# A change to a kernel

A Trainium2 kernel in Tile. Each change is traced through the code before it is run; then its result is given, and at the end why.

## The inputs

From the reference program:

~~~python
D_MODEL = 1024
BATCH = 1
SEQ = 1024
DEPTH = 1
GRID_W = 64
CTX_LEN = 256
RET_HEADS = 4
RET_DK = 128
RET_DV = 128
RET_CHUNK = 128
GLA_HEADS = 4
GLA_DK = 64
GLA_DV = 128
GLA_RANK = 16
GLA_TAU = 16.0
GLA_CHUNK = 64
RET_WIDTH = RET_HEADS * RET_DV
GLA_WIDTH = GLA_HEADS * GLA_DV
D_MIX = RET_WIDTH + GLA_WIDTH
D_FF = 2816
N_MOD = 9
ROPE_BASE = 10000.0
EPS = 1e-6
IN_WIDTHS = (RET_HEADS * RET_DK, RET_HEADS * RET_DK, RET_WIDTH, RET_WIDTH,
             GLA_HEADS * GLA_DK, GLA_HEADS * GLA_DK, GLA_WIDTH, GLA_WIDTH, GLA_RANK, GLA_RANK)
IN_COLS = sum(IN_WIDTHS)
IN_SPLITS = tuple(int(v) for v in np.cumsum(IN_WIDTHS)[:-1])
kernel_name = "hybrid_retention_gla_macaron_dit"
~~~

The reference program's inputs, by name, type and shape:

~~~text
x: float32 [1, 1024, 1024]
c: float32 [1, 1024]
ctx: float32 [1, 256, 1024]
c_ctx: float32 [1024]
ada_w: float32 [1, 1024, 9216]
ada_b: float32 [1, 9216]
norm1_w: float32 [1, 1024]
ffn1_w1: float32 [1, 1024, 2816]
ffn1_w3: float32 [1, 1024, 2816]
ffn1_w2: float32 [1, 2816, 1024]
norm2_w: float32 [1, 1024]
w_in: float32 [1, 1024, 3616]
ret_decay_f: float32 [1, 4]
ret_decay_b: float32 [1, 4]
ret_norm_w: float32 [1, 512]
gla_gate_w_f: float32 [1, 16, 256]
gla_gate_b_f: float32 [1, 256]
gla_gate_w_b: float32 [1, 16, 256]
gla_gate_b_b: float32 [1, 256]
gla_norm_w: float32 [1, 512]
w_out: float32 [1, 1024, 1024]
norm3_w: float32 [1, 1024]
ffn2_w1: float32 [1, 1024, 2816]
ffn2_w3: float32 [1, 1024, 2816]
ffn2_w2: float32 [1, 2816, 1024]
final_norm_w: float32 [1024]
~~~

## The kernel

This version passes the check below. Parts that the changes do not touch are left out, as marked.

~~~python
from contextlib import ExitStack
import numpy as np
import concourse.bass as bass
import concourse.tile as tile
from concourse import mybir
from concourse._compat import with_exitstack
F32 = mybir.dt.float32
F32R = mybir.dt.float32r
AF = mybir.ActivationFunctionType
ALU = mybir.AluOpType
PSUM = bass.MemoryType.PSUM
P = 128
D = 1024
KD = D // P
DFF = 2816
NF = DFF // P
LAT = 1024
CTX = 256
EPS = 1e-6
TGS = ((0, 512), (512, 512), (1024, 256))
ALLTG = (0, 1, 2)
LATTG = (0, 1)
class Trunk:
    def __init__(self, ctx, tc, I, out):
        self.tc, self.nc, self.I, self.out = tc, tc.nc, I, out
        self.ctx = ctx
        self.uid = 0
        self.cp = ctx.enter_context(tc.tile_pool(name="cp", bufs=1))
        self.hp = ctx.enter_context(tc.tile_pool(name="hp", bufs=1))
        self.mixd = self.nc.dram_tensor("mixd", (D, LAT), F32, kind="Internal").ap()
        self.xd = self.nc.dram_tensor("xd", (D, LAT), F32, kind="Internal").ap()
        for n, s in (("cgk", (256, CTX)), ("crk", (512, CTX)), ("cgv", (CTX, 512)), ("crv", (CTX, 512)), ("s0g", (4, P, P)),
                     ("s0r", (4, P, 2, P))):
            setattr(self, n, self.nc.dram_tensor(n, s, F32, kind="Internal").ap())
    def n(self, base):
        self.uid += 1
        return f"{base}_{self.uid}"
    def tile(self, pool, shape, dtype, tag, bufs=1):
        return pool.tile(shape, dtype, tag=tag, name=self.n(tag), bufs=bufs)
    def split(self, src, hi, lo, eng=None):
        nc = self.nc
        nc.scalar.activation(hi, src, AF.Copy)
        (eng or nc.vector).tensor_tensor(out=lo, in0=src, in1=hi.bitcast(F32), op=ALU.subtract)
    def load_w(self, src, pool=None, eng=None):
        nc = self.nc
        wc, nraw, nw = self.ring
        n = src.shape[1]
        raw = self.tile(self.wp, [P, wc], F32, "raw", nraw)[:, :n]
        hi = self.tile(pool or self.wp, [P, wc], F32R, "whi", 1 if pool else nw)[:, :n]
        lo = self.tile(pool or self.wp, [P, wc], F32R, "wlo", 1 if pool else nw)[:, :n]
        with self.tc.high_priority(offset=0 if eng else WPRI):
            nc.sync.dma_start(raw, src)
            self.split(raw, hi, lo, eng)
        return hi, lo
    def mm3(self, ps, wa, xa, start, stop):
        nc = self.nc
        nc.tensor.matmul(ps, wa[0], xa[0], start=start, stop=False)
        nc.tensor.matmul(ps, wa[0], xa[1], start=False, stop=False)
        nc.tensor.matmul(ps, wa[1], xa[0], start=False, stop=stop)
    def consts(self, cond):
        nc, I, cp = self.nc, self.I, self.cp
        self.cols = self.tile(cp, [P, I["cols"].shape[1]], F32, "cols")
        nc.sync.dma_start(self.cols, I["cols"])
        cond()
        self.ones = self.tile(cp, [P, P], F32, "ones")
        nc.vector.memset(self.ones, 1.0)
        self.mhalf = self.tile(cp, [P, 8], F32, "mhalf")
        nc.vector.memset(self.mhalf, -0.5)
        self.ident = self.tile(cp, [P, P], F32, "ident")
    def cond(self):
        self.mod = [self.tile(self.cp, [P, 72], F32, "modl"), self.tile(self.cp, [P, 40], F32, "modc")]
        self.cs = [self.cond_row("c")]
    def cond_row(self, name):
        nc = self.nc
        t = self.tile(self.dp, [P, D], F32, "cond" + name)
        for o in (0, 512):
            nc.sync.dma_start(t[:, o:o + 512], self.I[name][:, o:o + 512].broadcast_to([P, 512]))
            nc.scalar.activation(t[:, o:o + 512], t[:, o:o + 512], AF.Silu)
        return t
    def mod_col(self, j, ctxs, pool=None):
        nc = self.nc
        hs = []
        q = 512 if pool is None else D
        for o in range(0, D, q):
            t = self.tile(self.dp, [P, 512], F32, "ada", 3) if pool is None else self.tile(pool, [P, D], F32, "ada", 2)
            nc.sync.dma_start(t, self.I["adaT"][j, :, o:o + q])
            hs.append((o, t))
        w = {1: "norm1_w", 4: "norm2_w", 7: "norm3_w"}.get(j // 8)
        for s in ctxs:
            m = self.mod[s][:, j:j + 1]
            for o, t in hs:
                junk = self.tile(self.dp, [P, 512], mybir.dt.bfloat16, "junk", 1) if pool is None else t
                nc.vector.tensor_tensor_reduce(out=junk, in0=t, in1=self.cs[s][:, o:o + q], scale=1.0,
                                               scalar=m if o else self.col("ada_b")[:, j:j + 1],
                                               op0=ALU.mult, op1=ALU.add, accum_out=m)
            if w:
                nc.vector.tensor_scalar(out=m, in0=m, scalar1=1.0, scalar2=self.col(w)[:, j % 8:j % 8 + 1],
                                        op0=ALU.add, op1=ALU.mult)
            elif j // 8 in (2, 8):
                nc.vector.tensor_scalar(out=m, in0=m, scalar1=0.5, scalar2=None, op0=ALU.mult)
    def mcol(self, m, s=0):
        return self.mod[s][:, 8 * m:8 * m + 8]
    def col(self, name):
        o, n = COLS[name]
        return self.cols[:, o:o + n]
    def scr(self, pool, tag, bufs=2):
        if self.small:
            return self.tile(pool, [P, CTX], F32, {"nacc": "ghi2", "nrb": "ghi2"}.get(tag, "glo2"), 2)
        return self.tile(pool, [P, 512], F32, tag, bufs)
    def rstd(self, xk, n, pool, eng=None, one=False):
        nc = self.nc
        nb = n // P
        acc = self.scr(pool, "nacc", 1)
        for k in range(KD):
            if k == 0:
                nc.scalar.activation(acc[:, :n], xk[k], AF.Square)
            else:
                sq = self.scr(pool, "nsq")
                nc.scalar.activation(sq[:, :n], xk[k], AF.Square)
                (eng or nc.vector).tensor_tensor(out=acc[:, :n], in0=acc[:, :n], in1=sq[:, :n], op=ALU.add)
        ps = self.psN()
        for b in range(nb):
            nc.tensor.matmul(ps[:, b:b + 1], acc[:, b * P:(b + 1) * P], self.ones[:, 0:1], start=True, stop=True)
        r = self.tile(pool, [P, 8], F32, "nr", 2)
        nc.vector.tensor_scalar(out=r[:, :nb], in0=ps[:, :nb], scalar1=1.0 / D, scalar2=EPS, op0=ALU.mult, op1=ALU.add)
        nc.gpsimd.tensor_tensor(out=r[:, :nb], in0=r[:, :nb], in1=self.mhalf[:, :nb], op=ALU.pow)
        pr = ps if one else self.psN()
        for b in range(nb):
            dg = self.tile(pool, [P, P], F32, "ndiag", 1 if self.small else 2)
            nc.vector.tensor_scalar(out=dg, in0=self.ident, scalar1=r[:, b:b + 1], scalar2=None, op0=ALU.mult)
            nc.tensor.matmul(pr[:, b * P:(b + 1) * P], self.ones, dg, start=True, stop=True)
        rb = self.scr(pool, "nrb")
        nc.scalar.copy(rb[:, :n], pr[:, :n])
        return rb[:, :n]
    def norm_k(self, tg, k, a, b, rb, pool):
        nc = self.nc
        n = TGS[tg][1]
        t = self.scr(pool, "nt")[:, :n]
        hi, lo = self.h[tg][k]
        nc.vector.scalar_tensor_tensor(out=t, in0=self.x[tg][k], scalar=a[:, k:k + 1], in1=rb, op0=ALU.mult, op1=ALU.mult)
        nc.scalar.activation(hi, t, AF.Identity, bias=b[:, k:k + 1])
        nc.vector.scalar_tensor_tensor(out=lo, in0=t, scalar=b[:, k:k + 1], in1=hi.bitcast(F32), op0=ALU.add,
                                       op1=ALU.subtract)
    def norm_mod(self, tg, a, b, pool):
        rb = self.rstd(self.x[tg], TGS[tg][1], pool)
        for k in range(KD):
            self.norm_k(tg, k, a, b, rb, pool)
    def alloc_h(self, tgs, pool):
        for tg in tgs:
            n = TGS[tg][1]
            self.h[tg] = [(self.tile(pool, [P, n], F32R, f"hh{tg}{k}"), self.tile(pool, [P, n], F32R, f"hl{tg}{k}"))
                          for k in range(KD)]
    def ffn(self, w1, w3, w2, gates, tgs, last, pool, ws, first, between=None, done=None, after=None, prep=None, tick=None):
        nc, I = self.nc, self.I
        g = {}
        def s1(ps, tg):
            n = TGS[tg][1]
            s = self.tile(pool, [P, 512], F32, "silu", 3)
            nc.scalar.activation(s[:, :n], ps[:, :n], AF.Silu)
            return s
        def s3(ps, s, f, tg):
            n = TGS[tg][1]
            nc.vector.tensor_tensor(out=s[:, :n], in0=s[:, :n], in1=ps[:, :n], op=ALU.mult)
            hi = self.tile(pool, [P, n], F32R, f"ghi{tg}", 2)
            lo = self.tile(pool, [P, n], F32R, f"glo{tg}", 2)
            self.split(s[:, :n], hi, lo)
            g[f, tg] = (hi, lo)
        def Y(fs, order, after=None):
            w = [self.load_w(I[w2][f]) for f in fs]
            for tg, o, n in order:
                for m in range(KD):
                    ps = self.psB()
                    for i, f in enumerate(fs):
                        self.mm3(ps[:, :n], [t[:, m * P:(m + 1) * P] for t in w[i]], [t[:, o:o + n] for t in g[f, tg]],
                                 i == 0, i == len(fs) - 1)
                    x = self.x[tg][m][:, o:o + n]
                    nc.vector.scalar_tensor_tensor(out=x, in0=ps[:, :n], scalar=gates[int(tg == 2)][:, m:m + 1],
# ... lines 178 to 182 left out
        def H(w, tg):
            ps = self.psB() if tg == 2 else self.psA()
            self.proj(w, tg, ps)
            return ps
        def pair(f, tgs):
            w = self.load_w(I[w1][f])
            ss = {tg: s1(H(w, tg), tg) for tg in tgs}
            w = self.load_w(I[w3][f])
            for tg in tgs:
                s3(H(w, tg), ss[tg], f, tg)
        rng = lambda tgs: [(tg, 0, TGS[tg][1]) for tg in tgs]
        def first_k(pss, ids, tg, k):
            for i in ids:
                self.mm3(pss[i], self.wslice(ws[i], k), self.h[tg][k], k == 0, k == KD - 1)
        for tg in first:
            pss = [self.psB() if tg else self.psA() for _ in range(4)]
# ... lines 199 to 211 left out
        for f in range(2, NF, 2):
            w = self.load_w(I[w1][f])
            ss = {tg: s1(H(w, tg), tg) for tg in cur}
            if f > 2 and prev:
                Y(prev, rng(cur))
            w = self.load_w(I[w3][f])
            for tg in cur:
                s3(H(w, tg), ss[tg], f, tg)
            if between:
                between(f)
            if f == 2:
                Y(prev, rng(cur))
# ... lines 224 to 236 left out
    def first_w(self, w1, w3, pool, eng=None):
        I = self.I
        return [self.load_w(I[n][f], pool if (n, f) == (w3, 1) else None, eng) for f in range(2) for n in (w1, w3)]
    def load_x(self, pools, tgs, ks=tuple(range(KD))):
        nc, I = self.nc, self.I
        for tg in tgs:
            o, n = TGS[tg]
            self.x.setdefault(tg, [])
            for k in ks:
                t = self.tile(pools[tg], [P, n], F32, f"x{tg}{k}")
                src = I["xT"][k * P:(k + 1) * P, o:o + n] if tg < 2 else I["ctxT"][k * P:(k + 1) * P, :]
                nc.sync.dma_start(t, src)
                self.x[tg].append(t)
    def pe_order(self):
        return self.tc.manual_schedule(engines={mybir.EngineType.PE})
    def lg_setup(self):
        nc, I, cp = self.nc, self.I, self.cp2
        x = self.tile(cp, [P, 8], F32, "lgx")
        nc.sync.dma_start(x, I["decay"].broadcast_to([P, 8]))
        e = self.tile(cp, [P, 8], F32, "lge")
        nc.vector.memset(e, float(np.e))
        u = self.tile(cp, [P, 8], F32, "lgu")
        nc.vector.tensor_scalar(out=u, in0=x, scalar1=-1.0, scalar2=None, op0=ALU.mult)
        nc.vector.tensor_tensor(out=u, in0=u, in1=x, op=ALU.min)
        nc.gpsimd.tensor_tensor(out=u, in0=e, in1=u, op=ALU.pow)
        t = self.tile(cp, [P, 8], F32, "lgt")
        nc.vector.tensor_scalar(out=t, in0=u, scalar1=2.0, scalar2=None, op0=ALU.add)
# ... lines 264 to 270 left out
        nc.vector.tensor_tensor(out=e, in0=e, in1=u, op=ALU.mult)
        nc.vector.tensor_scalar(out=x, in0=x, scalar1=0.0, scalar2=None, op0=ALU.min)
        nc.vector.scalar_tensor_tensor(out=x, in0=e, scalar=-2.0, in1=x, op0=ALU.mult, op1=ALU.add)
        self.lg = x
        self.kd = {}
        for i, (nm, s, pos) in enumerate((("f", 0, 2), ("f0", 0, 3), ("b", 4, 0), ("b1", 4, 1))):
            t = self.tile(cp, [P, 4], F32, "kd" + nm)
# ... lines 278 to 281 left out
        self.cdec = self.tile(cp, [P, 8], F32, "cdec")
        nc.scalar.activation(self.cdec, x, AF.Exp, scale=float(P))
    def mix_setup(self):
        nc, I, cp = self.nc, self.I, self.cp2
        self.tab = self.tile(cp, [P, POSC + 4], F32, "tab")
        nc.sync.dma_start(self.tab, I["tab"])
        self.lg_setup()
        self.wg = self.tile(cp, [64, 4 * P], F32, "wg")
# ... lines 290 to 294 left out
        self.p89Tc = self.tile(cp, [32, CTX], F32, "p89Tc")
        self.p89T = {}
    def masks(self, pool):
        nc = self.nc
        self.msk = {}
        for i, h in enumerate((2, 4, 8, 16)):
            t = self.tile(pool, [P, P], F32, "mskf", 1)
            nc.sync.dma_start(t, self.I["lvlmask"][i])
            m = self.tile(pool, [P, P], mybir.dt.uint8, f"msk{h}")
# ... lines 304 to 306 left out
        for h in (1, 2, 4, 8, 16):
            self.zq[h] = [self.tile(pool, [P, 512], F32, f"z{n}{h}") for n in "qk"]
            for t in self.zq[h]:
                nc.gpsimd.memset(t, 0.0)
    def wslice(self, w, k):
        return [t[:, k * P:(k + 1) * P] for t in w]
    def proj(self, w, tg, ps, ks=tuple(range(KD))):
        n = TGS[tg][1]
        for k in ks:
            self.mm3(ps[:, :n], self.wslice(w, k), self.h[tg][k], k == ks[0], k == ks[-1])
    def load_v(self, pr, gla, tgs):
        if gla and pr == 0 and tgs == (2,):
            src, per, width = self.I["wgv0c"], 3, 288
        elif gla and pr == 0:
            src, per, width = self.I["wgv0"], 4, 288
        else:
            src, per, width = (self.I["wgv1"] if gla else self.I["wrv"][pr]), 4, 256
        ws = [self.load_w(src[i]) for i in range(src.shape[0])]
        return lambda k: [t[:, (k % per) * width:(k % per + 1) * width] for t in ws[k // per]], width
    def proj_v(self, pr, gla, tgs, vt, pool, dst=None):
        nc = self.nc
        wk, width = self.load_v(pr, gla, tgs)
        for tg in tgs:
# ... lines 330 to 332 left out
            for c in range(n // P):
                ps = self.psA()
                for k in range(KD):
                    hh = [t[:, c * P:(c + 1) * P] for t in self.h[tg][k]]
                    self.mm3(ps[:, :width], hh, wk(k), k == 0, k == KD - 1)
                if dst is None:
                    nc.scalar.copy(vt[:, 4 * tg + c, :], ps[:, :256])
                else:
                    t = self.tile(pool, [P, 512], F32, "silu", 3)[:, :256]
                    nc.scalar.copy(t, ps[:, :256])
                    nc.sync.dma_start(dst[c * P:(c + 1) * P, pr * 256:(pr + 1) * 256], t)
                if width > 256:
                    r = self.tile(pool, [P, 32], F32, "p89", 2)
                    nc.scalar.copy(r, ps[:, 256:288])
                    nc.tensor.transpose(pT[:32, c * P:(c + 1) * P], r, self.ident)
            if width > 256:
                if tg == 2:
                    nc.scalar.copy(self.p89Tc, pT[:32, :n])
                else:
                    if tg == 0:
                        t = self.tile(pool, [64, n], F32, "p89T", 1)
                    self.p89T[tg] = t[32 * tg:32 * tg + 32]
                    nc.scalar.copy(self.p89T[tg], pT[:32, :n])
    def psA(self):
        return self.tile(self.pp, [P, 512], F32, "psa", 4)
    def psB(self):
        return self.tile(self.pp, [P, 512], F32, "psb", 4)
    def dup(self, dst, src, u, n):
        nc = self.nc
        s = src[64 * u:64 * u + 64, :n]
        nc.sync.dma_start(dst[0:64, :n], s)
        nc.sync.dma_start(dst[64:128, :n], s)
    def gates(self, h, p89T, n, pool, step, X, wo=0):
# ... lines 366 to 370 left out
        nc.scalar.activation(a[:, :n], zp[:, :n], AF.Abs, bias=bias)
        nc.vector.tensor_scalar(out=gm[:, :n], in0=zp[:, :n], scalar1=bias, scalar2=0.0, op0=ALU.add, op1=ALU.min)
        nc.scalar.activation(a[:, :n], a[:, :n], AF.Exp, scale=-1.0)
        nc.scalar.activation(a[:, :n], a[:, :n], AF.Ln, bias=1.0)
        nc.vector.tensor_tensor(out=gm[:, :n], in0=gm[:, :n], in1=a[:, :n], op=ALU.subtract)
        for o in range(0, n, P):
            nc.vector.tensor_tensor_scan(X[:, o:o + P], self.ones, gm[:, o:o + P], X[:, o - 1:o] if o % step else 0.0,
                                         ALU.mult, ALU.add)
        return gm
    def ctx_gla(self, h, pool):
        nc = self.nc
# ... lines 382 to 387 left out
        X, E = self.t2(pool)[:, :n], self.t2(pool)[:, :n]
        gm = self.gates(h, self.p89Tc, n, pool, CTX, X)
        T = self.tile(pool, [P, 1], F32, "cT", 2)
        nc.vector.tensor_scalar(out=T, in0=X[:, n - 1:n], scalar1=1.0 / 16, scalar2=None, op0=ALU.mult)
        nc.vector.tensor_tensor(out=X[64:128], in0=X[64:128], in1=gm[64:128, :n], op=ALU.subtract)
        nc.scalar.activation(E[0:64], X[0:64], AF.Exp, bias=T[0:64], scale=-1.0 / 16)
        nc.scalar.activation(E[64:128], X[64:128], AF.Exp, scale=1.0 / 16)
        nc.vector.tensor_tensor(out=E, in0=E, in1=kd, op=ALU.mult)
        pt = self.psB()
# ... lines 397 to 427 left out
    def ctx_k(self, pool):
        nc, I = self.nc, self.I
        def feat(src, dst):
            w = self.load_w(src)
            ps = self.psB()
            self.proj(w, 2, ps)
            t = self.tile(pool, [P, 512], F32, "silu", 3)
            nc.scalar.copy(t[:, :CTX], ps[:, :CTX])
            nc.sync.dma_start(dst, t[:, :CTX])
# ... lines 437 to 440 left out
    def ctx_v(self, pool):
        for pr in range(2):
            self.proj_v(pr, True, (2,), None, pool, self.cgv)
        for pr in range(2):
            self.proj_v(pr, False, (2,), None, pool, self.crv)
    def t2(self, pool):
        return self.tile(pool, [P, 512], F32, "t2", NT2)
    def gate_proj(self, wsrc, pool):
        nc = self.nc
        w = self.load_w(wsrc)
        out = []
        for tg in LATTG:
            ps = self.psA()
            self.proj(w, tg, ps)
            t = self.tile(pool, [P, 512], F32, "sg", 4)
            nc.scalar.activation(t, ps, AF.Silu)
            out.append(t)
        return out
    def finish(self, on, tg, wcol, sg, hb, pool):
        nc = self.nc
# ... lines 461 to 463 left out
        if sg is None:
            t = self.tile(pool, [P, 512], F32, "qk", 8)
            nc.scalar.activation(t, pt, AF.Copy, scale=wcol)
            self.late[hb, tg] = t
        else:
            mx = self.t2(pool)
            nc.vector.scalar_tensor_tensor(out=mx, in0=pt, scalar=wcol, in1=sg[tg], op0=ALU.mult, op1=ALU.mult)
            nc.sync.dma_start(self.mixd[hb * P:(hb + 1) * P, tg * 512:(tg + 1) * 512], mx)
    def pow_half(self, r, ss, scale):
        nc = self.nc
        n = r.shape[1]
        nc.vector.tensor_scalar(out=r, in0=ss, scalar1=scale, scalar2=EPS, op0=ALU.mult, op1=ALU.add)
        nc.gpsimd.tensor_tensor(out=r, in0=r, in1=self.mhalf[:, :n], op=ALU.pow)
    def gla_proj_pair(self, pr, pool):
        nc, I = self.nc, self.I
        vt = self.tile(pool, [P, 8, 256], F32, "vt", 2)
        self.proj_v(pr, True, LATTG, vt, pool)
        qk = []
        for nm in ("wgq", "wgk"):
            w = self.load_w(I[nm][pr])
            for tg in LATTG:
                ps = self.psA()
                self.proj(w, tg, ps)
                t = self.tile(pool, [P, 512], F32, "qk", 8)
                nc.scalar.activation(t, ps, AF.Copy, scale=0.125 if nm == "wgq" else 1.0)
                qk.append(t)
        return vt, qk[:2], qk[2:]
    def ret_proj(self, h, pool):
        nc, I = self.nc, self.I
        out = {}
        ws = [self.load_w(I[nm][h]) for nm in ("wrq", "wrk")]
        for tg in LATTG:
            rope = self.tile(pool, [P, 2, 512], F32, "rope", 1)
            nc.sync.dma_start(rope, I["rope"][:, :, tg * 512:(tg + 1) * 512])
            for i in range(2):
                ps = self.psA()
                self.proj(ws[i], tg, ps)
                raw = self.tile(pool, [P, 512], F32, "rq", 1)
                nc.scalar.activation(raw, ps, AF.Copy, scale=1.0 if i else float(P) ** -0.5)
                sw = self.tile(pool, [P, 512], F32, "rs", 1)
                for a in range(4):
                    nc.sync.dma_start(sw[32 * a:32 * a + 32], raw[32 * (a ^ 1):32 * (a ^ 1) + 32])
                t = self.tile(pool, [P, 512], F32, "qk", 8)
# ... lines 507 to 509 left out
                out[i, tg] = t
        return [out[0, tg] for tg in LATTG], [out[1, tg] for tg in LATTG]
    def gla_gates(self, h, tg, pool):
        nc = self.nc
        L = self.tile(pool, [P, 512], F32, "L", 2)
# ... lines 515 to 519 left out
        g = self.t2(pool)
        nc.vector.tensor_scalar(out=g, in0=zp, scalar1=bias, scalar2=0.0, op0=ALU.add, op1=ALU.min)
        nc.scalar.activation(a, a, AF.Exp, scale=-1.0)
        nc.scalar.activation(a, a, AF.Ln, bias=1.0)
        nc.vector.tensor_tensor(out=g, in0=g, in1=a, op=ALU.subtract)
        src, o, n = g, 0, 256
        while n >= 4:
            v = src.rearrange("p (n t) -> p n t", t=2)
            nc.gpsimd.tensor_tensor(out=L[:, o:o + n], in0=v[:, :, 0], in1=v[:, :, 1], op=ALU.add)
            src, o, n = L[:, o:o + n], o + n, n // 2
        nc.scalar.activation(g, g, AF.Exp, scale=1.0 / 16)
        nc.scalar.activation(L[:, :508], L[:, :508], AF.Exp, scale=1.0 / 16)
        return g, L
    def gla_mix(self, h, vt, qp, kp, sg, pool):
        nc = self.nc
# ... lines 535 to 539 left out
        for tg in LATTG:
            A[tg], B[tg] = self.tile(pool, [P, 512], F32, f"A{tg}"), self.tile(pool, [P, 512], F32, f"B{tg}")
# ... lines 542 to 544 left out
        for hs in (1, 2, 4, 8, 16, 32, 64):
            blk = lambda t: t.rearrange("p (n t) -> p n t", t=2 * hs)
            lo, hi = slice(0, hs), slice(hs, 2 * hs)
            for tg in LATTG:
                a, bb = A[tg], B[tg]
                if hs <= 16:
                    ql, kl = self.zq[hs]
                    if hs == 1:
                        nc.scalar.activation(blk(ql)[f, :, lo], blk(a)[f, :, lo], AF.Copy, scale=2.0)
                        nc.scalar.activation(blk(ql)[b, :, hi], blk(bb)[b, :, hi], AF.Copy, scale=2.0)
                        nc.vector.tensor_tensor(out=a[f], in0=a[f], in1=g[tg][f], op=ALU.mult)
                        nc.gpsimd.tensor_tensor(out=bb[b], in0=bb[b], in1=g[tg][b], op=ALU.mult)
                    nc.vector.tensor_copy(blk(ql)[f, :, hi], blk(a)[f, :, hi])
                    nc.scalar.copy(blk(ql)[b, :, lo], blk(bb)[b, :, lo])
# ... lines 559 to 561 left out
                    for c in range(4):
                        s = slice(c * P, (c + 1) * P)
                        nc.tensor.matmul(ps[:, s], kl[:, s], ql[:, s], start=True, stop=True)
                    if hs == 16:
                        big[tg] = ps
                    elif hs == 1:
                        sc[tg] = self.tile(pool, [P, 512], F32, "sc", 2)
                        nc.scalar.copy(sc[tg], ps)
                    else:
                        nc.vector.copy_predicated(c3(sc[tg]), self.msk[hs].unsqueeze(1).to_broadcast([P, 4, P]), c3(ps))
                else:
                    for o in range(0, 512, 2 * hs):
                        r = o % P
                        l, m, e = slice(o, o + hs), slice(o + hs, o + 2 * hs), o + 2 * hs
                        nc.tensor.matmul(big[tg][r:r + hs, m], bb[f, l], a[f, m], start=True, stop=True)
                        nc.tensor.matmul(big[tg][r + hs:r + 2 * hs, l], a[b, m], bb[b, l], start=True, stop=True)
                if hs == 1:
                    e = g[tg]
                else:
                    o = 512 - 1024 // hs
                    e = L[tg][:, o:o + 512 // hs]
                e = e.rearrange("p (n t) -> p n t", t=2)
                bc = lambda i: e[:, :, i:i + 1].to_broadcast([P, 256 // hs, hs])
                nc.vector.tensor_tensor(out=blk(a)[:, :, hi], in0=blk(a)[:, :, hi], in1=bc(0), op=ALU.mult)
                nc.gpsimd.tensor_tensor(out=blk(bb)[:, :, lo], in0=blk(bb)[:, :, lo], in1=bc(1), op=ALU.mult)
        S = self.tile(pool, [P, 16, P], F32, "S", 1)
        nc.sync.dma_start(S[f, 0, :], self.s0g[h, f, :])
        nc.sync.dma_start(S[b, 7, :], self.s0g[h, b, :])
        psU = []
        for tg in LATTG:
# ... lines 592 to 602 left out
            for c in range(4):
                nc.tensor.matmul(pu[:, c * P:(c + 1) * P], kt[:, c * P:(c + 1) * P],
                                 vt[:, 4 * tg + c, u * P:(u + 1) * P], start=True, stop=True)
            psU.append(pu)
        U = lambda sl, c: psU[c // 4][sl, (c % 4) * P:(c % 4 + 1) * P]
        eT = lambda sl, c: L[c // 4][sl, 504 + c % 4:505 + c % 4]
# ... lines 609 to 612 left out
        for tg in LATTG:
# ... lines 614 to 621 left out
            ss = self.tile(pool, [P, 4], F32, "ss", 2)
            nc.vector.tensor_reduce(out=ss, in_=c3(sq), axis=mybir.AxisListType.X, op=ALU.add)
            r = self.tile(pool, [P, 4], F32, "rr", 2)
            self.pow_half(r, ss, 1.0 / P)
            on = self.t2(pool)
            for c in range(4):
                s = slice(c * P, (c + 1) * P)
                nc.scalar.activation(on[:, s], po[:, s], AF.Copy, scale=r[:, c:c + 1])
            self.finish(on, tg, self.col("gla_norm_w")[:, h:h + 1], sg, 4 + h, pool)
    def ret_mix(self, h, vt, q, k, sg, pool):
# ... lines 632 to 634 left out
        dec = self.tile(pool, [P, 4, P], F32, "dec", 1)
        lf, lb = self.lg[:, h:h + 1], self.lg[:, 4 + h:5 + h]
        for i, l in ((0, lf), (1, lb), (2, lf), (3, lb)):
            nc.scalar.activation(dec[:, i, :], tab(i), AF.Exp, scale=l)
        nc.vector.tensor_tensor(out=dec[:, 0, :], in0=dec[:, 0, :], in1=tab(4), op=ALU.mult)
        nc.vector.tensor_tensor(out=dec[:, 1, :], in0=dec[:, 1, :], in1=tab(5), op=ALU.mult)
        nc.vector.tensor_tensor(out=dec[:, 0, :], in0=dec[:, 0, :], in1=dec[:, 1, :], op=ALU.add)
        S = self.tile(pool, [P, 16, P], F32, "S", 1).rearrange("p (d c) e -> p d c e", d=2)
# ... lines 643 to 645 left out
        for tg in LATTG:
# ... lines 647 to 650 left out
            nc.scalar.copy(t, pt)
            kt.append(t)
        for d, tg in ((0, 0), (1, 1), (0, 1), (1, 0)):
            vd = self.t2(pool)
# ... lines 655 to 668 left out
        for tg in LATTG:
# ... lines 670 to 677 left out
            for d in range(2):
                t = self.t2(pool)
                nc.vector.tensor_tensor(out=c3(t), in0=c3(q[tg]), in1=dec[:, 2 + d:3 + d, :].to_broadcast([P, 4, P]),
                                        op=ALU.mult)
                qf.append(t)
            po = self.psB()
            with self.pe_order():
# ... lines 685 to 689 left out
            st = self.tile(pool, [P, 4, 6], F32, "bst", 2)
            mv = self.tile(pool, [P, 4, 2], F32, "bmv", 2)
# ... lines 692 to 695 left out
            r = self.tile(pool, [P, 4], F32, "rr", 2)
# ... lines 697 to 703 left out
    def lat_phase(self, pool):
        nc, I = self.nc, self.I
# ... lines 706 to 708 left out
        def gla_in(pr):
            gp[pr] = self.gla_proj_pair(pr, pool)
        def gla(h):
            sg = self.gate_proj(I["wgg"][h], pool)
            self.gla_mix(h, *gp[h // 2], sg, pool)
        def ret_in(pr):
            rv[pr] = self.tile(pool, [P, 8, 256], F32, "vt", 2)
            self.proj_v(pr, False, LATTG, rv[pr], pool)
        def ret(h, gate=True):
            q, k = self.ret_proj(h, pool)
            sg = self.gate_proj(I["wrg"][h], pool) if gate else None
            self.ret_mix(h, rv[h // 2], q, k, sg, pool)
        gla_in(0)
        for h in range(4):
            self.ctx_gla(h, pool)
        for h in range(4):
            self.ctx_ret(h, pool)
        gla(0)
        ret_in(0)
        ret(0)
        gla(1)
        ret(1)
        gla_in(1)
        gla(2)
        gla(3)
        ret_in(1)
        ret(2, False)
        ret(3, False)
        self.late_sg = {h: self.gate_proj(I["wrg"][h], pool) for h in (2, 3)}
    def dump(self, tiles):
        for tg in LATTG:
            o, n = TGS[tg]
            for k in range(KD):
                self.nc.sync.dma_start(self.out[k * P:(k + 1) * P, o:o + n], tiles[tg][k])
    def mixed_in(self, pool):
        nc = self.nc
        for tg in LATTG:
            for k in KORD:
                if (k, tg) in self.late:
                    raw = self.late[k, tg]
                    nc.vector.tensor_tensor(out=raw, in0=raw, in1=self.late_sg[k][tg], op=ALU.mult)
                else:
                    raw = self.tile(self.wp, [P, self.ring[0]], F32, "raw", self.ring[1])[:, :512]
                    nc.sync.dma_start(raw, self.mixd[k * P:(k + 1) * P, tg * 512:(tg + 1) * 512])
                self.split(raw, *self.h[tg][k])
    def mixed_out(self, gcol, after):
        nc, I = self.nc, self.I
        for tg in LATTG:
            for m in range(KD):
                w = self.load_w(I["wo"][m])
                ps = self.psA()
                self.proj(w, tg, ps, KORD)
                x = self.x[tg][m]
                nc.vector.scalar_tensor_tensor(out=x, in0=ps, scalar=gcol[:, m:m + 1], in1=x, op0=ALU.mult, op1=ALU.add)
            after(tg)
    def final(self, tg, o, n, pool):
        nc = self.nc
        xs = [t[:, o:o + n] for t in self.x[tg]]
        rb = self.rstd(xs, n, pool)
        c = tg * 512 + o
        for k in range(KD):
            t = self.tile(pool, [P, 512], F32, "no", 8)
            nc.vector.scalar_tensor_tensor(out=t[:, :n], in0=xs[k], scalar=self.col("final_norm_w")[:, k:k + 1],
                                           in1=rb, op0=ALU.mult, op1=ALU.mult)
            nc.sync.dma_start(self.out[k * P:(k + 1) * P, c:c + n], t[:, :n])
    def run(self, stop=None):
        nc, tc = self.nc, self.tc
        S = {}
        def opn(name, side="left"):
            S[name] = tc.tile_pool(name=name, bufs=1, reuse_waits="tile", side=side)
            return S[name].__enter__()
        def cls(name):
            S[name].__exit__(None, None, None)
        self.small = False
        self.pp = self.ctx.enter_context(self.tc.tile_pool(name="pp", bufs=1, space=PSUM, reuse_waits="tile"))
        self.wp, self.ring = opn("wp"), (D, 3, 3)
        xp = opn("xp", "right")
        self.dp = opn("dp", "right")
        self.consts(lambda: self.cond())
        self.x, self.h = {}, {}
        f1w = opn("f1w")
        I = self.I
        f1 = opn("f1")
        n1 = opn("n1")
        self.psN = self.psB
        for k in range(2):
            self.mod_col(8 + k, (0,))
            self.mod_col(k, (0,), n1)
        self.load_x((xp, xp, None), (0,))
        nc.sync.dma_start(self.ident, self.I["ident"])
        self.alloc_h((0, 1), self.hp)
        ws = []
        rb = {}
        def prep(tg, k):
            if k < 0:
                if tg == 0:
                    rb[0] = self.rstd(self.x[0], 512, n1)
                return
            if tg == 0 and k > 1:
                self.mod_col(8 + k, (0,), n1)
                self.mod_col(k, (0,), n1)
            self.norm_k(tg, k, self.mcol(1), self.mcol(0), rb[tg], n1)
            if tg == 0 and k < 3:
                for n, f in ((("w11", 0), ("w13", 0)), (("w11", 1),), (("w13", 1),))[k]:
                    ws.append(self.load_w(I[n][f], f1w if (n, f) == ("w13", 1) else None, nc.gpsimd))
            if tg == 0 and 2 <= k < 6:
                self.load_x((xp, xp, None), (1,), (2 * k - 4, 2 * k - 3))
            if tg == 0 and k == 5:
                rb[1] = self.rstd(self.x[1], 512, n1)
            if tg == 0 and k == KD - 1:
                self.cs.append(self.cond_row("c_ctx"))
        todo = [(8 * m + k, (0,)) for m in (2,) for k in range(KD)]
        todo += [(8 * m + k, (1,)) for k in range(KD) for m in (1, 0)]
        todo += [(16 + k, (1,)) for k in range(KD)]
        todo += [(8 * m + k, (0, 1) if m < 5 else (0,)) for m in (4, 3, 5, 7, 6, 8) for k in range(KD)]
        todo.reverse()
        def between(f):
            for _ in range(min(BETW.get(f, BETW[0]), len(todo))):
                with tc.high_priority(offset=-LOWPRI):
                    self.mod_col(*todo.pop())
            if f == CTXF:
                cls("n1")
                self.hc = opn("hc")
                self.load_x((None, None, self.hc), (2,))
                self.alloc_h((2,), self.hc)
                self.small = True
                self.psN = self.psB
                self.norm_mod(2, self.mcol(1, 1), self.mcol(0, 1), f1)
                self.psN = self.psA
                self.small = False
        count = [0]
        def tick():
            count[0] += 1
            if len(todo) <= TTHR and todo and count[0] % TICK == 0:
                with tc.high_priority(offset=-LOWPRI2):
                    self.mod_col(*todo.pop())
        def done():
            cls("dp")
            self.n2 = opn("n2", "right")
        def after(tg, o, n):
            s = int(tg == 2)
            self.alloc_h((tg,), self.hc if s else self.hp)
            if tg == 1:
                self.ctx_k(f1)
            self.norm_mod(tg, self.mcol(4, s), self.mcol(3, s), self.n2)
            for k in range(KD if not s else 0):
                c = TGS[tg][0]
                nc.sync.dma_start(self.xd[k * P:(k + 1) * P, c:c + n], self.x[tg][k])
        last = [(2, 0, 256), (0, 0, 512), (1, 0, 512)]
        self.ffn("w11", "w13", "w12", [self.mcol(2, 0), self.mcol(2, 1)], ALLTG, last, f1, ws, LATTG, between, done,
                 after, prep, tick)
        cls("n2"), cls("xp")
        self.cp2 = opn("cp2", "right")
        self.mix_setup()
        self.ctx_v(f1)
        cls("hc"), cls("f1"), cls("f1w"), cls("wp")
        self.wp, self.ring = opn("wp"), (1152, 2, 2)
        mx = opn("mx")
        self.lat_phase(mx)
        self.alloc_h((0, 1), self.hp)
        self.mixed_in(mx)
        cls("mx"), cls("wp"), cls("cp2")
        self.wp, self.ring = opn("wp"), (D, 3, 3)
        xp = opn("xp")
        self.x = {}
        for tg in LATTG:
            o, n = TGS[tg]
            self.x[tg] = [self.tile(xp, [P, n], F32, f"x{tg}{k}") for k in range(KD)]
            for k in range(KD):
                nc.sync.dma_start(self.x[tg][k], self.xd[k * P:(k + 1) * P, o:o + n])
        n3 = opn("n3")
        self.psN = self.psB
        self.mixed_out(self.mcol(5), lambda tg: (self.alloc_h((tg,), self.hp),
                                                 self.norm_mod(tg, self.mcol(7), self.mcol(6), n3)))
        f2w = opn("f2w")
        ws = self.first_w("w21", "w23", f2w)
        f2 = opn("f2")
        self.psN = self.psA
        last = [(0, 0, 512), (1, 0, 256), (1, 256, 256)]
        self.ffn("w21", "w23", "w22", [self.mcol(8)], LATTG, last, f2, ws, LATTG,
                 after=lambda tg, o, n: self.final(tg, o, n, n3))
        cls("f2"), cls("f2w"), cls("n3"), cls("xp"), cls("wp")
NT2 = 5
POSC = 6 * P
WPRI = 200
LOWPRI = 600
CTXF = 2
BETW = {2: 32, 0: 6}
TICK = 3
LOWPRI2 = 0
TTHR = 0
KORD = (0, 4, 1, 5, 6, 7, 2, 3)
COLS = {}
_o = 0
for _n, _w in (("ada_b", 72), ("norm1_w", 8), ("norm2_w", 8), ("norm3_w", 8), ("final_norm_w", 8),
               ("ret_norm_w", 4), ("gla_norm_w", 4), ("gla_b", 4)):
    COLS[_n] = (_o, _w)
    _o += _w
@with_exitstack
def trunk(ctx, tc, I, out, stop=None):
    Trunk(ctx, tc, I, out).run(stop)
def layout(inputs):
    g = {k: np.ascontiguousarray(v) for k, v in inputs.items()}
    c = np.ascontiguousarray
    A = {}
    A["xT"] = c(g["x"][0].T)
    A["ctxT"] = c(g["ctx"][0].T)
    A["c"] = c(g["c"].reshape(1, D))
    A["c_ctx"] = c(g["c_ctx"].reshape(1, D))
    A["adaT"] = c(g["ada_w"][0].T).reshape(72, P, D)
    def cols(v):
        return v.reshape(-1, P).T
    bf, bb = (g[f"gla_gate_b_{d}"][0].reshape(4, 64) for d in "fb")
    g["gla_b"] = np.concatenate([bf, bb], axis=1)
    A["cols"] = c(np.concatenate([cols(g[n].reshape(-1)) for n in COLS], axis=1))
    for i in (1, 2):
        for j in (1, 3):
            w = g[f"ffn{i}_w{j}"][0].reshape(KD, P, NF, P).transpose(2, 1, 0, 3)
            A[f"w{i}{j}"] = c(w).reshape(NF, P, D)
        A[f"w{i}2"] = g[f"ffn{i}_w2"][0].reshape(NF, P, D)
    w = g["w_in"][0]
    parts = np.split(w, np.cumsum([512] * 4 + [256] * 2 + [512] * 2), axis=1)
    def chunks(m):
        return c(m.reshape(KD, P, -1, P).transpose(2, 1, 0, 3)).reshape(-1, P, D)
    for nm, i in (("wrq", 0), ("wrk", 1), ("wrg", 3), ("wgq", 4), ("wgk", 5), ("wgg", 7)):
        A[nm] = chunks(parts[i])
    def vpack(m, per):
        kk = -(-KD // per)
        m = m.reshape(KD, P, m.shape[1])
        m = np.concatenate([m, np.zeros((kk * per - KD,) + m.shape[1:], m.dtype)], axis=0)
        m = m.reshape(kk, per, P, -1).transpose(0, 2, 1, 3).reshape(kk, P, -1)
        return c(m)
    A["wrv"] = np.stack([vpack(parts[2][:, i * 256:(i + 1) * 256], 4) for i in range(2)])
    A["wgv0"] = vpack(np.concatenate([parts[6][:, :256], parts[8]], axis=1), 4)
    A["wgv0c"] = vpack(np.concatenate([parts[6][:, :256], parts[8]], axis=1), 3)
    A["wgv1"] = vpack(parts[6][:, 256:], 4)
    A["wo"] = chunks(g["w_out"][0])
    A["wgf"], A["wgb"] = g["gla_gate_w_f"][0], g["gla_gate_w_b"][0]
    A["decay"] = c(np.concatenate([g["ret_decay_f"][0], g["ret_decay_b"][0]])).reshape(1, 8)
    j, i = np.arange(P)[:, None], np.arange(P)[None, :]
    full = np.ones((P, 1))
    A["tab"] = c(np.concatenate([np.maximum(i - j, 0), np.maximum(j - i, 0), full * (i + 1), full * (P - i),
                                 i >= j, j >= i, j, j + P, P - 1 - j, 2 * P - 1 - j], axis=1).astype(np.float32))
    lv = [(i // (2 * h) == j // (2 * h)) & (i // h != j // h) for h in (2, 4, 8)] + [i // 16 != j // 16]
    A["lvlmask"] = c(np.stack(lv).astype(np.float32))
    tok = np.arange(LAT)
    d = np.arange(P)
    fr = (10000.0 ** (-np.arange(32) / 32)).astype(np.float32)[d % 32]
    pos = np.where(d[:, None] < 64, tok[None, :] // 64, tok[None, :] % 64).astype(np.float32)
    ang = (pos * fr[:, None]).astype(np.float64)
    sgn = np.where(d % 64 < 32, -1.0, 1.0)[:, None]
    A["rope"] = c(np.stack([np.cos(ang), np.sin(ang) * sgn], axis=1).astype(np.float32))
    A["ident"] = np.eye(P, dtype=np.float32)
    return A
def kernel(**inputs):
    import concourse.bacc as bacc
    from concourse.bass_utils import run_bass_kernel_spmd
    nc = bacc.Bacc("TRN2", target_bir_lowering=False, num_devices=1)
    arrays = layout(inputs)
    I = {k: nc.dram_tensor(f"in_{k}", v.shape, F32, kind="ExternalInput").ap() for k, v in arrays.items()}
    out = nc.dram_tensor("out_xT", (D, LAT), F32, kind="ExternalOutput").ap()
    with tile.TileContext(nc) as tc:
        trunk(tc, I, out)
    r = run_bass_kernel_spmd(nc, [{f"in_{k}": v for k, v in arrays.items()}], core_ids=[0])
    return np.ascontiguousarray(r.results[0]["out_xT"].T).reshape(1, LAT, D)
~~~

## The check

Each version is built for the chip and then run in the instruction-level simulator with its race detector on. The run must end, and the outputs must be finite and agree with the reference within bounds. A version can fail by a data race, a semaphore race, a deadlock, NaN or inf, wrong values, a read of memory that it has not written, or a refusal by the build. The simulator fills memory that was never written with NaN and refuses most reads of bytes that still belong to an earlier tile. Tile gives a tile its slot at its first write; tiles of one tag take their slots in the order in which the code first writes them, while other ready work may be reordered; a deadlock over slots is found when the kernel is built.

## Change 1, to the kernel above

~~~diff
--- before.py
+++ after.py
@@ -70,6 +70,8 @@
     def cond(self):
         self.mod = [self.tile(self.cp, [P, 72], F32, "modl"), self.tile(self.cp, [P, 40], F32, "modc")]
         self.cs = [self.cond_row("c")]
+        self.junk = self.tile(self.dp, [P, D], mybir.dt.bfloat16, "junk")
+        self.ada = 0
     def cond_row(self, name):
         nc = self.nc
         t = self.tile(self.dp, [P, D], F32, "cond" + name)
@@ -77,20 +79,26 @@
             nc.sync.dma_start(t[:, o:o + 512], self.I[name][:, o:o + 512].broadcast_to([P, 512]))
             nc.scalar.activation(t[:, o:o + 512], t[:, o:o + 512], AF.Silu)
         return t
+    def ada_tile(self):
+        self.ada += 1
+        i = self.ada % 3
+        if i == 0:
+            return self.tile(self.dp, [P, D], F32, "ada")
+        return self.tile(self.f1w, [P, D], F32R, "whi" if i == 1 else "wlo").bitcast(F32)
     def mod_col(self, j, ctxs, pool=None):
         nc = self.nc
-        hs = []
-        q = 512 if pool is None else D
-        for o in range(0, D, q):
-            t = self.tile(self.dp, [P, 512], F32, "ada", 3) if pool is None else self.tile(pool, [P, D], F32, "ada", 2)
-            nc.sync.dma_start(t, self.I["adaT"][j, :, o:o + q])
-            hs.append((o, t))
+        if pool is None:
+            t, hs = self.ada_tile(), (0,)
+        else:
+            t, hs = self.tile(pool, [P, D], F32, "ada", 2), (0, 512) if j % 8 < 2 else (0,)
+        q = D // len(hs)
+        for o in hs:
+            nc.sync.dma_start(t[:, o:o + q], self.I["adaT"][j, :, o:o + q])
         w = {1: "norm1_w", 4: "norm2_w", 7: "norm3_w"}.get(j // 8)
         for s in ctxs:
             m = self.mod[s][:, j:j + 1]
-            for o, t in hs:
-                junk = self.tile(self.dp, [P, 512], mybir.dt.bfloat16, "junk", 1) if pool is None else t
-                nc.vector.tensor_tensor_reduce(out=junk, in0=t, in1=self.cs[s][:, o:o + q], scale=1.0,
+            for o in hs:
+                nc.vector.tensor_tensor_reduce(out=self.junk[:, :q], in0=t[:, o:o + q], in1=self.cs[s][:, o:o + q], scale=1.0,
                                                scalar=m if o else self.col("ada_b")[:, j:j + 1],
                                                op0=ALU.mult, op1=ALU.add, accum_out=m)
             if w:
@@ -786,13 +794,13 @@
         self.dp = opn("dp", "right")
         self.consts(lambda: self.cond())
         self.x, self.h = {}, {}
-        f1w = opn("f1w")
+        self.f1w = opn("f1w")
         I = self.I
         f1 = opn("f1")
         n1 = opn("n1")
         self.psN = self.psB
         for k in range(2):
-            self.mod_col(8 + k, (0,))
+            self.mod_col(8 + k, (0,), n1)
             self.mod_col(k, (0,), n1)
         self.load_x((xp, xp, None), (0,))
         nc.sync.dma_start(self.ident, self.I["ident"])
@@ -810,7 +818,7 @@
             self.norm_k(tg, k, self.mcol(1), self.mcol(0), rb[tg], n1)
             if tg == 0 and k < 3:
                 for n, f in ((("w11", 0), ("w13", 0)), (("w11", 1),), (("w13", 1),))[k]:
-                    ws.append(self.load_w(I[n][f], f1w if (n, f) == ("w13", 1) else None, nc.gpsimd))
+                    ws.append(self.load_w(I[n][f], self.f1w if (n, f) == ("w13", 1) else None, nc.gpsimd))
             if tg == 0 and 2 <= k < 6:
                 self.load_x((xp, xp, None), (1,), (2 * k - 4, 2 * k - 3))
             if tg == 0 and k == 5:
@@ -822,10 +830,12 @@
         todo += [(16 + k, (1,)) for k in range(KD)]
         todo += [(8 * m + k, (0, 1) if m < 5 else (0,)) for m in (4, 3, 5, 7, 6, 8) for k in range(KD)]
         todo.reverse()
-        def between(f):
-            for _ in range(min(BETW.get(f, BETW[0]), len(todo))):
+        def mods(n):
+            for _ in range(min(n, len(todo))):
                 with tc.high_priority(offset=-LOWPRI):
                     self.mod_col(*todo.pop())
+        def between(f):
+            mods(BETW.get(f, BETW[0]))
             if f == CTXF:
                 cls("n1")
                 self.hc = opn("hc")
@@ -836,6 +846,7 @@
                 self.norm_mod(2, self.mcol(1, 1), self.mcol(0, 1), f1)
                 self.psN = self.psA
                 self.small = False
+                mods(8)
         count = [0]
         def tick():
             count[0] += 1
@@ -893,7 +904,7 @@
 WPRI = 200
 LOWPRI = 600
 CTXF = 2
-BETW = {2: 32, 0: 6}
+BETW = {2: 24, 0: 6}
 TICK = 3
 LOWPRI2 = 0
 TTHR = 0
~~~

### Trace

1. The hunks in order.
- `cond` adds `self.junk`, [P, 1024] bf16 in `dp`, and the counter `self.ada = 0`.
- `ada_tile` is new. It rotates over three one-slot homes: `dp` tag "ada" (F32), and `f1w` tags "whi" and "wlo" (F32R, bitcast to F32).
- `mod_col` now uses one [P, 1024] tile per call, with one or two column pieces, and every reduce writes `self.junk[:, :q]`.
- `run` renames `f1w` to `self.f1w`. The first four modulation columns all use `n1`.
- `prep` passes `self.f1w` to `load_w`.
- `mods(n)` is split out of `between`, with `mods(8)` added after the context norm; `BETW[2]` goes from 32 to 24.

2. Names before use. `self.dp = opn("dp", "right")` precedes `self.consts(lambda: self.cond())`, so the junk tile has its pool. `self.f1w = opn("f1w")` precedes every `mod_col` call, and `ada_tile` is reached only from `mods` and `tick`. The expression `t, hs = self.tile(...), (0, 512) if j % 8 < 2 else (0,)` parses as a tile and a conditional tuple. No name is read before it is set.

3. Arithmetic of one column. For j = 8 with `n1`: hs = (0, 512), q = 512. The DMAs fill t[:, 0:512] and t[:, 512:1024]. The first reduce starts from `ada_b[:, 8]` and leaves its sum in m; the second takes `scalar=m` and adds columns 512 to 1023. For j = 10 in `prep`: j % 8 = 2, hs = (0,), q = 1024, one DMA and one reduce starting from `ada_b`. For j = 16 with pool None: the same single pass. Every byte of t that is read has been written, and `self.cs[s]` is 1024 wide. The sums cover the same 1024 products; only the grouping changes.

4. Is the reduce still legal with bf16 output? Its operands are one bf16 output and fp32 SBUF inputs, with `accum_out=m` in an fp32 tile. The sum goes to m, and nobody reads junk. Both tensor inputs start at partition 0, so the Trainium skill's warning about Vector inputs in different quadrants is not met. In the two-piece case the second instruction reads the m written by the first. The Vector engine page warns that a same-engine read after write needs a wait; Tile tracks `scalar=m` against `accum_out=m` and emits it.

5. Shared junk. One tile is now written by all columns, formerly `t` itself in the `n1` case. All writers are on VectorE and Tile records write after write. There are no readers, so an overwritten value does no harm.

6. Space. `dp` held two condition rows (8192 bytes), three 2048-byte ada tiles and a 1024-byte junk: 15360 bytes. It now holds 8192 + 4096 + 2048 = 14336. In `f1w` the tags keep [P, 1024] at 4 bytes with one slot, since `wc` is D = 1024. `n1` "ada" already had two [P, 1024] slots. Nothing grows.

7. Does borrowing `f1w` overwrite live weights? `load_w` puts w13 of f = 1 there in `prep(0, 2)`: `pool or self.wp`, one slot each for "whi" and "wlo". The first `ada_tile` gives i = 1, hence "whi"; the second "wlo"; the third `dp`. Tile gives the slot to the ada tile only after the release of the weight tile, which depends on all its accessors. The printed accessors are the split and `first_k` with `self.wslice(ws[i], k)`, in the block before `for f in range(2, NF, 2)`. The first `mods` is in `between(2)`, later in the code.

8. Could a later read of ws[3] close a slot cycle? That would need a use of `ws` traced after `between(2)`. Lines 199 to 211 and 224 to 236 of `ffn` are left out. In the printed loop body only `self.load_w` results are used, and `pair(f, tgs)` loads its own weights. The three-slot `wp` ring also has to give up the earlier entries of `ws` for the loads at f = 2. Nothing printed shows a late use; this remains the residual doubt.

9. Rotation over trips. Call 1 whi, call 2 wlo, call 3 dp, call 4 whi, which waits for the reduces of call 1. Those need the DMA, `cs` and `ada_b`, and the earlier reduces that write junk. With ctxs (0, 1) both reduces of a call read the same t before release. Call 80: 80 % 3 = 2, wlo. All are traced at one low priority, in code order, and no other tile uses these tags after the weights. No cycle appears.

10. The dtype view. `.bitcast(F32)` on a whole F32R tile already occurs for h in `norm_k`. The DMA copies fp32 to an fp32 view, so it does not cast, which the DMA page reserves to GpSimd. The reduce reads the fp32 view; no matmul reads an ada tile, so unrounded bytes never reach a float32r operand.

11. Was the reduction to 24 enough for the context norm? `todo` pops 8 entries of m = 2 for the latent, then 16 entries (1 and 0 per k) for the context: exactly 24. `norm_mod(2, self.mcol(1, 1), self.mcol(0, 1), f1)` follows them. The next 8 are `(16 + k, (1,))`, the context gate; `mods(8)` writes them still inside `between(2)`. Any `Y` for tg = 2 comes after `between(2)`, as `if f == 2: Y(prev, rng(cur))` does, so the gate is written first in code order.

12. Does the list empty in time? Total 8 + 16 + 8 + 48 = 80. At f = 2: 24 + 8 = 32. Then six each at f = 4 to 18, eight trips, 48. The total of 80 is reached at the same f as before, so a `dp` closed by `done` meets no later column. `tick` with TTHR = 0 never pops.

13. `cs[1]` and pool closing. `cond_row("c_ctx")` is appended at `prep(0, 7)`, before the first context column. `n1` closes after its last ada tile, since `mods` never uses `n1`; the new `mods(8)` after `cls("n1")` takes its ada tiles only from `dp` and `f1w`, both open.

14. Weighing. The riskiest new access is the ada DMA into the "whi" slot of `f1w` over the w13 weights; the one-slot tag with Tile's release after `first_k`, and the placement of `between` in the later loop, close it. The counts agree with every consumer. The forecast is a pass, with a slot deadlock from an unseen late use of `ws` as the remaining risk.

Verdict before the run: it passes the check (chance of passing: 87 in 100).

### Result

The version passed the check.

## Why change 1 passed

A near version read memory that it had not written, or went out of bounds:

~~~text
RuntimeError: Attempt to read data for sbuf tensor modc_3_76 (id: 8) accessed memory that's uninitialized
~~~

From that version to this one (the hunks that bear on the fault; 5 others are left out):

~~~diff
--- before.py
+++ after.py
@@ -823,8 +831,10 @@
         todo += [(8 * m + k, (0, 1) if m < 5 else (0,)) for m in (4, 3, 5, 7, 6, 8) for k in range(KD)]
         todo.reverse()
-        def between(f):
-            for _ in range(min(BETW.get(f, BETW[0]), len(todo))):
+        def mods(n):
+            for _ in range(min(n, len(todo))):
                 with tc.high_priority(offset=-LOWPRI):
                     self.mod_col(*todo.pop())
+        def between(f):
+            mods(BETW.get(f, BETW[0]))
             if f == CTXF:
                 cls("n1")
@@ -837,4 +847,5 @@
                 self.psN = self.psA
                 self.small = False
+                mods(8)
         count = [0]
         def tick():
@@ -894,8 +905,8 @@
 LOWPRI = 600
 CTXF = 2
-BETW = {2: 24, 0: 0}
-TICK = 1
+BETW = {2: 24, 0: 6}
+TICK = 3
 LOWPRI2 = 0
-TTHR = 48
+TTHR = 0
 KORD = (0, 4, 1, 5, 6, 7, 2, 3)
 COLS = {}
~~~

The easiest place to break is the schedule of `todo`: `BETW[2]` falls to 24, so the queue must reach the context gate, `todo += [(16 + k, (1,)) for k in range(KD)]`, another way. The first 24 pops are 8 latent gate columns and 16 context shift and scale columns, what `norm_mod(2, self.mcol(1, 1), self.mcol(0, 1), f1)` reads. Then `mods(8)` writes the eight gate columns, inside `between(f)`, ahead of any `Y` for tg = 2. `BETW` entry `0: 6` drains the remaining 48 in eight trips.

The near version has the same 24 but no `mods(8)`, and `0: 0`, `TICK = 1`, `TTHR = 48`. After 24 pops 56 remain. `between` pops none later, and `tick` needs `len(todo) <= TTHR`; 56 exceeds 48, so it never starts. Columns 16 to 23 of "modc" are never written, and the simulator reports `modc_3_76` as uninitialized. The reader is likely the `scalar_tensor_tensor` in `Y` taking `gates[int(tg == 2)]`, as the message names only the tensor. The rule (a read needs an earlier write) comes from the message; the count comes from the code.

On a chip. No chip run of this version is shown, and a pass in the simulator leaves that open.

The trace in hindsight. The forecast was right. Step 11 decided it: 24 entries reach the context norm and `mods(8)` then writes the gate before any `Y` for tg = 2; step 12 recounts 80 = 32 + 48 correctly and notes that `tick` never pops. Steps 7 and 8 rest partly on left-out lines of `ffn` for the last use of `ws[3]`; step 12 relies on the unseen call of `done`, and step 13 on the unseen order of `prep` calls. The pass settles those doubts for the simulator: no slot cycle, no late column after `dp` closes. Step 14 ranked the borrowed "whi" slot as the riskiest; the near run shows the column schedule was the sharper risk, which step 11 had closed.

To carry over. When a change spreads queued work over several triggers, count the queue after each trigger and test every threshold against the count left, so that each consumer's entries are popped before its first read.
